# A change to a kernel

A Trainium2 kernel in Tile. Each change is traced through the code before it is run; then its result is given, and at the end why.

## The inputs

From the reference program:

~~~python
D_MODEL = 1024
BATCH = 1
SEQ = 256
DEPTH = 2
A_HEADS = 4
A_DK = 128
A_DV = 256
A_QK = A_HEADS * A_DK
A_V = A_HEADS * A_DV
GATE_SOFT_CAP = 15.0
B_HEADS = 8
B_DK = 128
B_DV = 128
B_WIDTH = B_HEADS * B_DK
CONV_K = 4
CHUNK = 64
D_FF = ((8 * D_MODEL // 3 + 255) // 256) * 256
DEEPNORM_ALPHA = (2.0 * DEPTH) ** 0.25
DEEPNORM_BETA = (8.0 * DEPTH) ** -0.25
LN_EPS = 1e-5
RMS_EPS = 1e-6
IN_SIZES = (A_QK, A_QK, A_V, A_V, A_HEADS, A_HEADS, 3 * B_WIDTH, B_WIDTH, B_HEADS, B_HEADS, D_MODEL, D_MODEL)
N_IN = sum(IN_SIZES)
SPLIT_POINTS = tuple(int(v) for v in np.cumsum(IN_SIZES)[:-1])
HEAD_DIM = 64
D_RNN = D_MODEL // 2
H_RNN = D_RNN // HEAD_DIM
RNN_BLOCK = D_RNN // H_RNN
CONV_W = 4
RG_C = 8.0
H_FOX = (D_MODEL // 2) // HEAD_DIM
FOX_W = H_FOX * HEAD_DIM
H_SB = D_MODEL // HEAD_DIM
SB_W = H_SB * HEAD_DIM
D_FF_2 = 11 * D_MODEL // 4
Q_BLOCK = 128
N_EVEN = (DEPTH + 1) // 2
N_ODD = DEPTH // 2
HY_IN = 2 * D_RNN + 3 * FOX_W + H_FOX
HY_MIX = D_RNN + FOX_W
def setup_inputs(seed=0):
    out = dict(first_inputs(seed))
    for name, value in second_inputs(seed + 1).items():
        if name != "x":
            out[name + "_2"] = value
    return out
def setup_inputs(seed=0):
    import zlib
    import numpy as np
    out = dict(_drawn_inputs(seed))
    spreads = {}
    factors = {'b_igate': 8.0,
     'g_mlstm_norm': 49.804,
     'g_gdn_norm': 8.0,
     'rg_conv_b_2': 3.22,
     'rg_gate_b_2': 23.084,
     'fox_qk_norm_2': 4.15}
    for name, (base, spread) in spreads.items():
        noise = np.random.default_rng([zlib.crc32(name.encode()), seed]).standard_normal(out[name].shape)
        drawn = base * np.exp(spread * noise) if base else spread * noise
        out[name] = jnp.asarray(drawn.astype(out[name].dtype))
    for name, factor in factors.items():
        out[name] = (out[name] * factor).astype(out[name].dtype)
    return out
~~~

## The kernel

This version passes the check below. Parts that the changes do not touch are left out, as marked.

~~~python
import math
from contextlib import ExitStack
import concourse.bass as bass
from concourse import mybir
from concourse.masks import make_identity
F32 = mybir.dt.float32
F32R = mybir.dt.float32r
BF16 = mybir.dt.bfloat16
AF = mybir.ActivationFunctionType
ALU = mybir.AluOpType
AX = mybir.AxisListType
PSUM = bass.MemoryType.PSUM
DRAM = bass.MemoryType.DRAM
P = 128
T = 256
D = 1024
KD = D // P
DFF = 2816
FFN_BLOCKS = [(512 * j, 512) for j in range(5)] + [(2560, 256)]
DEPTH = 2
ALPHA = (2.0 * DEPTH) ** 0.25
LN_EPS = 1e-5
RMS_EPS = 1e-6
NEG = -30000.0
def bc(ap, axis, n):
    a = ap.unsqueeze(axis)
    shape = list(a.shape)
    shape[axis] = n
    return a.to_broadcast(shape)
class Task:
    def __init__(self, gen):
        self.gen, self.due, self.after, self.done = gen, 0.0, (), False
class XT:
    def __init__(self, hl):
        self.hl, self.ready = hl, [None, None]
class Net:
    RAW_BUFS = 4
    W_BUFS = 8
    FFN_EXTRA = 6
    LATE = 1
    SB_EXTRA = 6
    SB_V = (1, 2)
    def __init__(self, tc, a, es):
# ... lines 44 to 48 left out
        self.cp = es.enter_context(tc.tile_pool(name="const", bufs=1))
        self.wp = es.enter_context(tc.tile_pool(name="weights", bufs=1))
        self.xp = es.enter_context(tc.tile_pool(name="xs", bufs=1))
        self.pp = es.enter_context(tc.tile_pool(name="psum", bufs=1, space=PSUM))
        self.dp = es.enter_context(tc.tile_pool(name="bounce", bufs=2, space=DRAM))
        self.x = []
        for m in range(2):
            t = self.cp.tile([P, D], F32, name=f"x{m}")
            nc.sync.dma_start(out=t, in_=a["x"][0, m * P:(m + 1) * P])
            self.x.append(t)
        self.consts()
    def spawn(self, gen):
        t = Task(gen)
        self.step(t)
        if not t.done:
            self.tasks.append(t)
        return t
    def step(self, t):
        was, self.pumping = self.pumping, True
        try:
            d = next(t.gen)
            t.after, d = d if isinstance(d, tuple) else ((), d)
            t.due = self.clock + d
        except StopIteration:
            t.done = True
        self.pumping = was
    def runnable(self, t):
        if t.after:
            if not all(o is None or o.done for o in t.after):
                return False
            t.after = ()
            t.due = max(t.due, self.clock)
        return t.due <= self.clock
    def pump(self):
        if self.pumping:
            return
        again = True
        while again:
            again = False
            for t in list(self.tasks):
                if self.runnable(t):
                    self.step(t)
                    again = True
            self.tasks = [t for t in self.tasks if not t.done]
    def wait(self, *ts):
        ts = [t for t in ts if t is not None]
        while not all(t.done for t in ts):
            self.pump()
            if all(t.done for t in ts):
                break
            self.clock = min(t.due for t in self.tasks if not t.after)
    def mm(self, out, lhsT, rhs, start=True, stop=True):
        n = 1
        for d in rhs.shape[1:]:
            n *= d
        self.clock += n * (4 if rhs.dtype == F32 else 1) / 2400.0
        self.nc.tensor.matmul(out, lhsT, rhs, start=start, stop=stop)
    def tp(self, out, src, ident=None):
        self.clock += src.shape[0] * 2 / 2400.0
        self.nc.tensor.transpose(out, src, self.ident if ident is None else ident)
    def pool(self, name, side=None):
        return self.tc.tile_pool(name=name, bufs=1, side=side, reuse_waits="tile")
    def banks(self, **n):
        self.nbanks = dict(n, pg=3)
        self.ph = self.tc.tile_pool(name="banks", bufs=1, space=PSUM, reuse_waits="tile")
        return self.ph
    def nm(self, s):
        self.n += 1
        return f"{s}_{self.n}"
    def tile(self, pool, shape, tag, bufs=1, dt=F32, pad=None):
        return pool.tile(shape, dt, tag=tag, bufs=bufs, name=self.nm(tag), padded_shape=pad)
    def ps(self, shape, tag="acc"):
        pool = self.pp if tag == "pg" else self.bp
        return self.tile(pool, shape, tag, self.nbanks[tag], pad=[P, 512] if len(shape) == 2 else None)
    def consts(self):
        nc, cp = self.nc, self.cp
        self.ident = cp.tile([P, P], F32, name="ident")
        make_identity(nc, self.ident)
        self.identr = cp.tile([P, P], F32R, name="identr")
        nc.vector.tensor_copy(self.identr, self.ident)
        self.triu = cp.tile([P, T], F32, name="triu")
        nc.vector.memset(self.triu, 1.0)
        nc.gpsimd.affine_select(self.triu, self.triu, [[1, T]], ALU.is_ge, 0.0, 0, -1)
        self.triur = cp.tile([P, T], F32R, name="triur")
# ... lines 133 to 135 left out
        with self.pool("masks") as mp:
            for name, step, cm, base in masks:
                tmp = mp.tile([P, P], F32, name=name + "_t")
                r = cp.tile([P, P], F32R, name=name)
# ... lines 140 to 143 left out
        blk = cp.tile([P, P // 16], F32, name="blk")
# ... lines 145 to 147 left out
        self.even, self.odd, self.nodd = (cp.tile([P, 1], F32, name=w) for w in ("even", "odd", "nodd"))
# ... lines 149 to 151 left out
        self.mhalf = cp.tile([P, 1], F32, name="mhalf")
        nc.vector.memset(self.mhalf, -0.5)
        self.zero = cp.tile([P, 1], F32, name="zero")
        nc.vector.memset(self.zero, 0.0)
    def wload(self, src, extra=None):
        nc = self.nc
        out = []
        kt, n = src.shape[0] // P, src.shape[1]
        src = src.rearrange("(k p) n -> p k n", p=P)
        kc = 1024 // n
        for k in range(0, kt, kc):
            w = min(kc, kt - k)
            raw = self.tile(self.wp, [P, w, n], "raw", self.RAW_BUFS, pad=[P, kc, n])
            nc.sync.dma_start(out=raw, in_=src[:, k:k + w])
            pool, bufs = extra[:2] if extra and k // kc >= extra[2] else (self.wp, self.W_BUFS)
            hi = self.tile(pool, [P, w, n], "hi", bufs, F32R, pad=[P, kc, n])
            lo = self.tile(pool, [P, w, n], "lo", bufs, F32R, pad=[P, kc, n])
            nc.scalar.copy(hi, raw)
            nc.vector.tensor_tensor(lo, raw, hi.bitcast(F32), op=ALU.subtract)
            out += [(hi[:, j], lo[:, j]) for j in range(w)]
        return out
    def ahead(self, n=None):
        n = len(self.later) if n is None else n
        self.early += [self.wload(s) for s in self.later[:n]]
        self.later = self.later[n:]
    def wfirst(self, src):
        return self.early.pop(0) if self.early else self.wload(src)
    def wsmall(self, srcs, tiles):
        nc = self.nc
        raw, hi, lo = tiles
        c = 0
        for s in srcs:
            nc.gpsimd.dma_start(out=raw[:, :, c:c + s.shape[1]], in_=s.rearrange("(k p) n -> p k n", p=P))
            c += s.shape[1]
        nc.vector.tensor_copy(hi, raw)
        nc.vector.tensor_tensor(lo, raw, hi.bitcast(F32), op=ALU.subtract)
        return [(hi[:, k], lo[:, k]) for k in range(KD)]
    def mm3(self, ps, a, b, start, stop):
        self.mm(ps, a[1], b[0], start=start, stop=False)
        self.mm(ps, a[0], b[0], start=False, stop=False)
        self.mm(ps, a[0], b[1], start=False, stop=stop)
        self.pump()
    def tok(self, xT, wk, m):
        self.wait(xT.ready[m])
        n = wk[0][0].shape[1]
        ps = self.ps([P, n], "pg")
        for k, w in enumerate(wk):
            xs = [t[:, k, m * P:(m + 1) * P] for t in xT.hl]
            self.mm3(ps, xs, w, k == 0, k == len(wk) - 1)
        return ps
    def feat(self, xT, wk, j):
        self.wait(*xT.ready)
        ps = self.ps([P, T], "pg")
        for k, w in enumerate(wk):
            ws = [t[:, j * P:(j + 1) * P] for t in w]
            self.mm3(ps, ws, [t[:, k] for t in xT.hl], k == 0, k == len(wk) - 1)
        return ps
    def feat2(self, xT, wk, j):
        self.wait(*xT.ready)
        ps = self.ps([P, 2, T], "pg")
        for i in range(2):
            for k, w in enumerate(wk):
                ws = [t[:, (j + i) * P:(j + i + 1) * P] for t in w]
                self.mm3(ps[:, i], ws, [t[:, k] for t in xT.hl], k == 0, k == len(wk) - 1)
        return ps
    def to_T(self, src, nblk, m, xT, kb, scale=None, delay=0.0, tag="tr"):
        yield delay
        for q in range(0, nblk, 4):
            nb = min(4, nblk - q)
            ps = self.ps([P, 4, P], tag)
            for j in range(nb):
                self.tp(ps[:, j], src[:, (q + j) * P:(q + j + 1) * P])
            self.split(ps[:, :nb], [t[:, kb + q:kb + q + nb, m * P:(m + 1) * P] for t in xT.hl], scale)
            yield 1.0
    def split(self, ps, out, scale=None):
        nc = self.nc
        hi, lo = out
        if scale is None:
            nc.scalar.copy(hi, ps)
            nc.vector.tensor_tensor(lo, ps, hi.bitcast(F32), op=ALU.subtract)
        else:
            nc.scalar.mul(hi, ps, scale)
            nc.vector.scalar_tensor_tensor(lo, ps, scale, hi.bitcast(F32), op0=ALU.mult, op1=ALU.subtract)
    def new_T(self, pool=None, tag="xT"):
        return XT([self.tile(pool or self.xp, [P, KD, T], tag + s, dt=F32R) for s in ("h", "l")])
    def rsqrt(self, out, v, scale=None, eps=None):
        nc = self.nc
        if scale is not None:
            nc.vector.tensor_scalar(out, v, scale, eps, op0=ALU.mult, op1=ALU.add)
        else:
            nc.vector.tensor_scalar(out, v, eps, None, op0=ALU.add)
        shape = list(out.shape)
        mh = self.mhalf[:shape[0], 0:1]
        if len(shape) == 3:
            mh = mh.unsqueeze(2)
        nc.gpsimd.tensor_tensor(out, out, mh.to_broadcast(shape), op=ALU.pow)
    def bcast_row(self, pool, src, tag, n):
        t = self.tile(pool, [P, n], tag)
        self.nc.gpsimd.dma_start(out=t, in_=src.partition_broadcast(P))
        return t
    def layernorm(self, m, g, b, fp):
        nc = self.nc
        x = self.x[m]
        st = self.tile(fp, [P, 2, 6], "lnst", 2)
        for n in range(2):
            nc.vector.bn_stats(out=st[:, n], in_=x[:, n * 512:(n + 1) * 512])
        mv = self.tile(fp, [P, 2], "lnmv", 2)
        nc.vector.bn_aggr(out=mv, in_=st)
        rs = self.tile(fp, [P, 1], "lnrs", 2)
# ... lines 261 to 265 left out
    def next_input(self, rms, fp):
        nc = self.nc
        xT = self.new_T()
        g = None if rms is None else self.bcast_row(fp, rms, "rmsg", D)
        def fill(m, delay):
            if g is None:
                xT.ready[m] = self.spawn(self.to_T(self.x[m], KD, m, xT, 0, delay=delay, tag="pg"))
                return
            xn = self.tile(self.wp, [P, D], "raw", self.RAW_BUFS)
            ms = self.tile(fp, [P, 1], "ms", 2)
            nc.scalar.activation(xn, self.x[m], AF.Square, accum_out=ms)
            self.rsqrt(ms, ms, 1.0 / D, RMS_EPS)
            for n in range(2):
                c = slice(n * 512, (n + 1) * 512)
                nc.vector.scalar_tensor_tensor(xn[:, c], self.x[m][:, c], ms, g[:, c], op0=ALU.mult, op1=ALU.mult)
            xT.ready[m] = self.spawn(self.to_T(xn, KD, m, xT, 0, delay=delay + 4.0, tag="pg"))
        return xT, fill
    def x_T(self):
        xT = self.new_T()
        for m in range(2):
            xT.ready[m] = self.spawn(self.to_T(self.x[m], KD, m, xT, 0, tag="pg"))
        return xT
    def ffn(self, xT, w_up, w_down, finish, fp):
# ... lines 289 to 292 left out
        def down(j, m, st):
            hT, dw = st
            self.wait(hT.ready[m])
            kt = FFN_BLOCKS[j][1] // P
            for k in range(kt):
                hs = [t[:, k, m * P:(m + 1) * P] for t in hT.hl]
                for n in range(2):
                    self.mm3(acc[m][n], hs, dw[n][k], j == 0 and k == 0, j == nb - 1 and k == kt - 1)
        sts = []
        for j, (c0, w) in enumerate(FFN_BLOCKS):
            gw, uw = [self.wfirst(w_up[:, c:c + w]) for c in (c0, DFF + c0)]
            hT = XT([self.tile(fp, [P, 4, T], "hT" + s, 2, F32R) for s in ("h", "l")])
            if j == 0:
                for m in range(2):
                    sg = self.tile(fp, [P, 512], "sg", 2)
# ... lines 308 to 310 left out
            else:
                for i in range(0, w // P, 2):
                    pg, pu = [self.feat2(xT, ws, i) for ws in (gw, uw)]
                    sg = self.tile(fp, [P, 2, T], "sg", 2)
# ... lines 315 to 333 left out
            def fin(m, acc):
                nonlocal nxt
                for n in range(2):
                    xs = self.x[m][:, n * 512:(n + 1) * 512]
                    nc.vector.scalar_tensor_tensor(xs, xs, ALPHA, acc[n], op0=ALU.mult, op1=ALU.add)
                self.layernorm(m, g, b, fp)
                nxt = nxt or self.next_input(rms, fp)
                nxt[1](m, 7.0)
            self.ffn(xT, a["w_ffn_up"][l], a["w_ffn_down"][l], fin, fp)
        return nxt[0]
    def first_mix(self, l, xT):
        nc, a = self.nc, self.a
        w_in = a["w_in"][l]
        with self.pool("mix") as mp, self.banks(acc=3, tr=2) as self.bp:
            num = self.tile(mp, [P, 2, D], "num")
            og = self.tile(mp, [P, 2, D], "og")
            es = ExitStack()
            pa = es.enter_context(self.pool("gdn", "right"))
            with self.pool("mlstm") as pm:
# ... lines 353 to 358 left out
                t_0 = self.spawn(self.gdn_solve(0, gt, g0, og, pa))
                self.wait(t_a)
            eb = ExitStack()
            pm = eb.enter_context(self.pool("branches"))
            haT = self.mlstm_out(l, xT, w_in, gt, num, mp, pm)
            self.wait(t_0)
            g1 = self.gdn_keys(1, xT, w_in, gt, pa)
            self.gdn_vq(1, xT, w_in, gt, g1, pa)
            t_1 = self.spawn(self.gdn_solve(1, gt, g1, og, pa))
            y = self.tile(mp, [P, KD, T], "num")
            self.branch_a(l, xT, w_in, haT, y, mp)
            hbT = self.gdn_out(l, xT, w_in, gt, og, (t_0, t_1), mp, pm)
            self.wait(t_1)
            es.close()
            with self.pool("out", "right") as pb:
# ... lines 374 to 377 left out
    def gates(self, l, xT, w_in, mp, pa, pm):
        nc, a = self.nc, self.a
        V, S = nc.vector, nc.scalar
        mm = nc.tensor.matmul
        tl = self.tile
# ... lines 383 to 401 left out
        pf = self.few(xT, wsm, pa, "k2", 3)
# ... lines 403 to 413 left out
    def few(self, xT, wk, pool, tag, bufs):
        n = wk[0][0].shape[1]
        self.wait(*xT.ready)
        ps = self.ps([n, T], "pg")
        for k, w in enumerate(wk):
            self.mm3(ps, w, [t[:, k] for t in xT.hl], k == 0, k == KD - 1)
        f = self.tile(pool, [n, T], tag, bufs, pad=[P, T])
        self.nc.vector.tensor_copy(f, ps)
        return f
    def few_rows(self, f):
        n = f.shape[0]
        pt = self.ps([P, 2, n], "tr")
        for m in range(2):
            self.tp(pt[:, m], f[:, m * P:(m + 1) * P], self.ident[:n, :n])
        return pt
    def gate_chain(self, pf, bias, sm, coef, t, mp, pm):
        nc = self.nc
        V, S, mm = nc.vector, nc.scalar, self.mm
        yield 1.0
        V.tensor_tensor(sm, self.few_rows(pf), bc(bias, 1, 2), op=ALU.add)
# ... lines 434 to 461 left out
        ar = self.tile(mp, [4, T], "ga", 6, pad=[4, 512])
# ... lines 463 to 473 left out
    def softplus(self, out, x, pool, shape):
        nc = self.nc
        t = self.tile(pool, shape, "sp_t")
        nc.vector.scalar_tensor_tensor(t, x, -1.0, x, op0=ALU.mult, op1=ALU.max)
        nc.scalar.activation(t, t, AF.Exp, scale=-1.0)
        nc.scalar.activation(t, t, AF.Ln, bias=1.0)
        nc.vector.scalar_tensor_tensor(out, x, 0.0, t, op0=ALU.max, op1=ALU.add)
    def conv2silu(self, out, ps, cw, blk, pool):
        nc = self.nc
        w = [cw[:, j * 24 + blk:j * 24 + blk + 1] for j in range(4)]
        c = self.tile(pool, [P, T], "cv", 3)
        nc.scalar.mul(c, ps, w[3])
        for s in (1, 2, 3):
            nc.vector.scalar_tensor_tensor(c[:, s:], ps[:, :T - s], w[3 - s], c[:, s:], op0=ALU.mult, op1=ALU.add)
        nc.scalar.activation(out, c, AF.Tanh, scale=0.5)
        nc.vector.scalar_tensor_tensor(out, out, 1.0, c, op0=ALU.add, op1=ALU.mult)
    def gdn_keys(self, hg, xT, w_in, gt, pa):
        tl = self.tile
        g = dict(ktok=tl(pa, [P, 2, 4, P], "ktok"), ss=tl(pa, [P, 2, 4], "ss", 2), knT=tl(pa, [P, 4, T], "knT"))
        w = self.wload(w_in[:, 4104 + 512 * hg:4104 + 512 * hg + 512])
        ts = [self.spawn(self.key_rows(g, i, self.feat(xT, w, i), gt["cw"], 8 + 4 * hg + i, pa)) for i in range(4)]
        g["keys"] = self.spawn(self.gdn_inverse(hg, gt, g, ts, pa))
        return g
    def key_rows(self, g, i, ps, cw, blk, pa):
        S = self.nc.scalar
        k2 = self.tile(pa, [P, T], "k2", 3)
        self.conv2silu(k2, ps, cw, blk, pa)
        yield 3.5
        pt = self.ps([P, 2, P], "tr")
        for m in range(2):
            self.tp(pt[:, m], k2[:, m * P:(m + 1) * P])
        S.copy(g["ktok"][:, :, i], pt)
        junk = self.tile(pa, [P, P], "junk", 1, BF16)
        for m in range(2):
            S.activation(junk, pt[:, m], AF.Square, accum_out=g["ss"][:, m, i:i + 1])
    def gdn_inverse(self, hg, gt, g, ts, pa):
        nc = self.nc
        V, S, tl, mm = nc.vector, nc.scalar, self.tile, self.mm
# ... lines 512 to 514 left out
        E = g["E"] = tl(pa, [P, 2, 4, P], "E")
        U = g["U"] = tl(pa, [P, 2, 4, P], "U")
# ... lines 517 to 551 left out
        s1 = self.dp.tile([8, 8, 16, 16], F32, name=self.nm("s1"), tag="s1")
# ... lines 553 to 571 left out
        s2 = self.dp.tile([8, 8, 2, 16, 16], F32, name=self.nm("s2"), tag="s2")
        dma(out=s2.rearrange("b s t i c -> (b s) (t i c)"), in_=db.rearrange("p t i c -> p (t i c)"))
        C = tl(pa, [P, 8, 2, 16], "C")
# ... lines 575 to 579 left out
    def gdn_vq(self, hg, xT, w_in, gt, g, pa):
        tl = self.tile
        h0 = hg * 4
        g["vt"] = tl(pa, [P, 2, 4, P], "vt")
        w = self.wload(w_in[:, 5128 + 512 * hg:5128 + 512 * hg + 512])
        ts = [self.spawn(self.value_rows(g, i, self.feat(xT, w, i), gt["cw"], 16 + h0 + i, pa)) for i in range(4)]
        g["qT"] = tl(pa, [P, 4, T], "qT")
        g["fq"] = tl(pa, [P, 2, 4], "fq", 2)
        w = self.wload(w_in[:, 3080 + 512 * hg:3080 + 512 * hg + 512])
        ts += [self.spawn(self.query_norm(g, i, self.feat(xT, w, i), gt["cw"], h0 + i, pa)) for i in range(4)]
        g["vq"] = ts
    def value_rows(self, g, i, ps, cw, blk, pa):
        v2 = self.tile(pa, [P, T], "k2", 3)
        self.conv2silu(v2, ps, cw, blk, pa)
        yield 3.5
        pt = self.ps([P, 2, P], "tr")
        for m in range(2):
            self.tp(pt[:, m], v2[:, m * P:(m + 1) * P])
        self.nc.scalar.mul(g["vt"][:, :, i], pt, 0.5)
    def query_norm(self, g, i, ps, cw, blk, pa):
        qT = g["qT"]
        self.conv2silu(qT[:, i], ps, cw, blk, pa)
        q2 = self.tile(pa, [P, T], "k2", 3)
        self.nc.scalar.activation(q2, qT[:, i], AF.Square)
        yield 4.0
        pq = self.ps([P, 2], "tr")
        for m in range(2):
            self.mm(pq[:, m:m + 1], q2[:, m * P:(m + 1) * P], self.ones[:, 0:1])
        self.nc.vector.tensor_copy(g["fq"][:, :, i], pq)
    def doubling(self, g, m, pa):
        nc = self.nc
        V, S, tl, mm = nc.vector, nc.scalar, self.tile, self.mm
# ... lines 612 to 617 left out
        Y = tl(pa, [P, 4, 32], "Yn", 2, pad=[P, 4, 64])
# ... lines 619 to 621 left out
        py = self.ps([P, 4, 16])
# ... lines 623 to 637 left out
        py = self.ps([P, 4, 32])
# ... lines 639 to 641 left out
        Y = tl(pa, [P, 4, 32], "Yn", 2, pad=[P, 4, 64])
# ... lines 643 to 662 left out
        py = self.ps([P, 4, 64])
        for i in range(4):
            mm(py[hi, i], U[lo, i, hi], c64[lo, 1, i])
        Y = tl(pa, [P, 4, 64], "Yn", 2)
# ... lines 667 to 676 left out
        V, S, tl, mm = nc.vector, nc.scalar, self.tile, self.mm
# ... lines 678 to 680 left out
        ts = [self.spawn(self.doubling(g, m, pa)) for m in range(2)]
# ... lines 682 to 739 left out
    def mlstm_v(self, xT, w_in, pm):
        nc = self.nc
        va = self.tile(pm, [P, 2, 4, T + 1], "va")
        nc.vector.memset(va[:, :, :, T:T + 1], 1.0)
        ws = [self.wfirst(w_in[:, 1024 + 512 * n:1536 + 512 * n]) for n in range(2)]
        for m in range(2):
            for n, w in enumerate(ws):
                nc.scalar.copy(va[:, m, 2 * n:2 * n + 2, :T], self.tok(xT, w, m).rearrange("p (h c) -> p h c", c=T))
        return va
    def mlstm_qk(self, xT, w_in, pm):
        qaT = self.tile(pm, [P, 4, T], "qaT")
        kaT = self.tile(pm, [P, 4, T], "kaT")
        for c0, dst, sc in ((0, qaT, P ** -0.5), (512, kaT, 1.0)):
            w = self.wload(w_in[:, c0:c0 + 512])
            for i in range(4):
                self.nc.scalar.mul(dst[:, i], self.feat(xT, w, i), sc)
        return qaT, kaT
    def mlstm(self, va, qaT, kaT, gt, num, mp, pa):
        nc = self.nc
        V, S, tl, mm = nc.vector, nc.scalar, self.tile, self.mm
# ... lines 760 to 763 left out
        for h in range(4):
# ... lines 765 to 770 left out
            W = tl(mp, [P, 384], "ga", 6, pad=[P, 512])
# ... lines 772 to 796 left out
    def gate(self, xT, wg, m, mp):
        t = self.tile(mp, [P, 512], "ga", 6)
        self.nc.scalar.activation(t, self.tok(xT, wg, m), AF.Tanh, scale=0.5)
        return t
    def mlstm_out(self, l, xT, w_in, gt, num, mp, pm):
        nc, a = self.nc, self.a
        V, tl = nc.vector, self.tile
        fh = gt["fh"]
        haT = self.new_T(pm, "haT")
        ts = []
        for n in range(2):
# ... lines 808 to 810 left out
            for m in range(2):
                t = self.gate(xT, w, m, mp)
                V.scalar_tensor_tensor(t, t, 1.0, gh, op0=ALU.add, op1=ALU.mult)
                for h in (2 * n, 2 * n + 1):
                    hs = slice(h * T, (h + 1) * T)
                    V.scalar_tensor_tensor(num[:, m, hs], num[:, m, hs], fh[:, m, h:h + 1],
                                           t[:, h * T - n * 512:(h + 1) * T - n * 512], op0=ALU.mult, op1=ALU.mult)
                ts.append(self.spawn(self.to_T(num[:, m, c], 4, m, haT, 4 * n, delay=2.6)))
        for m in range(2):
            haT.ready[m] = self.spawn(self.join(ts[m::2]))
        return haT
    def join(self, ts):
        yield tuple(ts), 0.0
    def gate2(self, xT, wg, i, mp):
        t = self.tile(mp, [P, 2, T], "ga", 6)
        self.nc.scalar.activation(t, self.feat2(xT, wg, i), AF.Tanh, scale=0.5)
        return t
    def branch_a(self, l, xT, w_in, haT, y, mp):
        nc, a = self.nc, self.a
        for n in range(2):
            wg = self.wload(w_in[:, 7192 + 512 * n:7704 + 512 * n])
            wb = self.wload(a["w_branch_a"][l][:, n * 512:(n + 1) * 512])
            for i in (0, 2):
                t = self.gate2(xT, wg, i, mp)
                j = 4 * n + i
                nc.vector.scalar_tensor_tensor(y[:, j:j + 2], t, 1.0, self.feat2(haT, wb, i), op0=ALU.add, op1=ALU.mult)
    def gdn_out(self, l, xT, w_in, gt, og, solved, mp, pm):
        nc, a = self.nc, self.a
        V, S, tl = nc.vector, nc.scalar, self.tile
# ... lines 840 to 842 left out
        hbT = self.new_T(pm, "haT")
        ts = []
        def rows(n, m, t3):
            yield (solved[n],), 0.0
            for i in range(4):
                h = 4 * n + i
                hs = slice(h * P, (h + 1) * P)
                V.scalar_tensor_tensor(og[:, m, hs], og[:, m, hs], fo[:, m, h:h + 1], t3[:, i], op0=ALU.mult, op1=ALU.mult)
            yield from self.to_T(og[:, m, n * 512:(n + 1) * 512], 4, m, hbT, 4 * n, delay=1.2)
        for n in range(2):
            w = self.wload(w_in[:, 6152 + 512 * n:6664 + 512 * n])
            for m in range(2):
                ps = self.tok(xT, w, m)
                t = tl(mp, [P, 512], "ga", 6)
                S.activation(t, ps, AF.Tanh, scale=0.5)
                V.scalar_tensor_tensor(t, t, 1.0, ps, op0=ALU.add, op1=ALU.mult)
                t3 = t.rearrange("p (h c) -> p h c", c=P)
                V.tensor_tensor(t3, t3, bc(gg, 1, 4), op=ALU.mult)
                ts.append(self.spawn(rows(n, m, t3)))
        for m in range(2):
            hbT.ready[m] = self.spawn(self.join(ts[m::2]))
        return hbT
    def branch_b(self, l, xT, w_in, hbT, y, mp, pb):
        nc, a = self.nc, self.a
        V = nc.vector
        yT = self.new_T(pb, "yT")
        wg = [self.wload(w_in[:, 8216 + 512 * n:8728 + 512 * n]) for n in range(2)]
        gs = [self.gate2(xT, wg[j // 2], 2 * (j % 2), mp) for j in range(4)]
        wb = [self.wload(a["w_branch_b"][l][:, n * 512:n * 512 + 512]) for n in range(2)]
        for j, t in enumerate(gs):
            V.scalar_tensor_tensor(t, t, 1.0, self.feat2(hbT, wb[j // 2], 2 * (j % 2)), op0=ALU.add, op1=ALU.mult)
            c = slice(2 * j, 2 * j + 2)
            V.tensor_tensor(t, t, y[:, c], op=ALU.add)
            self.split(t, [u[:, c] for u in yT.hl], 0.5)
            if j == 1:
                wo = self.wo_load(a["w_out"][l], pb, 4)
        return yT, wo
    def mix_out(self, l, yT, wo, pb):
        a, V = self.a, self.nc.vector
        g = self.bcast_row(pb, a["ln1_g"][l], "lng", D)
        b = self.bcast_row(pb, a["ln1_b"][l], "lnb", D)
        xT, fill = self.next_input(None, pb)
        def fin(m, ps):
            for n in range(2):
                xs = self.x[m][:, n * 512:(n + 1) * 512]
                V.scalar_tensor_tensor(xs, xs, ALPHA, ps[n], op0=ALU.mult, op1=ALU.add)
            self.layernorm(m, g, b, pb)
            fill(m, 7.0)
        self.mixed(yT, [(k, None) for k in range(KD)], wo, fin, 2, 2)
        return xT
    def run(self, phases, xT=None):
        self.later = phases[0][1]
        self.ahead()
        xT = xT or self.x_T()
        for i, (f, _) in enumerate(phases):
            self.later = list(phases[i + 1][1]) if i + 1 < len(phases) else []
            xT = f(xT)
    def ffn2(self, l, i, xT, rms, out=None):
        nc, a = self.nc, self.a
        with self.pool("ffn2") as fp, self.banks(acc=4, tr=1) as self.bp:
            nxt = None if out is not None else self.next_input(rms, fp)
            def fin(m, acc):
                for n in range(2):
                    c = slice(n * 512, (n + 1) * 512)
                    xs = self.x[m][:, c]
                    nc.vector.scalar_tensor_tensor(xs, acc[n], 0.5, xs, op0=ALU.mult, op1=ALU.add)
                    if nxt is None:
                        nc.sync.dma_start(out=out[0, m * P:(m + 1) * P, c], in_=xs)
                if nxt:
                    nxt[1](m, 2.0)
            self.ffn(xT, a["ffn_w_in_2"][l, i], a["ffn_w_out_2"][l, i], fin, fp)
            return nxt and nxt[0]
    def wo_load(self, w, fp, extra):
        return [self.wload(w[:, n * 512:(n + 1) * 512], (fp, extra, max(0, 8 - extra - 4 * n))) for n in range(2)]
    def mixed(self, yT, parts, wo, finish, late, first):
        self.ahead()
        ps = {}
        def run(m, n, ks):
            if (m, n) not in ps:
                ps[m, n] = self.ps([P, 512], "pg")
            for j in ks:
                k, task = parts[j]
                self.wait(task)
                self.mm3(ps[m, n], [t[:, k, m * P:(m + 1) * P] for t in yT.hl], wo[n][k], j == 0, j == KD - 1)
        order = ((0, 0), (0, 1), (1, 0), (1, 1))
        cut = KD - late
        for mn in order[:first]:
            run(*mn, range(cut))
        for j, (m, n) in enumerate(order):
            run(m, n, range(cut if j < first else 0, KD))
            if n:
                finish(m, [ps[m, 0], ps[m, 1]])
    def mixed_add(self, yT, parts, wo, rms, fp):
        xT, fill = self.next_input(rms, fp)
        def fin(m, ps):
            for n in range(2):
                xs = self.x[m][:, n * 512:(n + 1) * 512]
                self.nc.vector.tensor_tensor(xs, xs, ps[n], op=ALU.add)
            fill(m, 2.0)
        self.mixed(yT, parts, wo, fin, self.LATE, 3)
        return xT
    def pv(self, Pm, v, h, fp):
        pt = self.ps([P, 3, P], "tr")
        for j in range(3):
            self.tp(pt[:, j], Pm[:, j * P:(j + 1) * P])
        PT = self.tile(fp, [P, 3, P], "PT", 2)
        self.nc.scalar.copy(PT, pt)
        yield 1.2
        po = self.ps([P, 2, 64], "tr")
        vs = [v[:, m, h * 64:(h + 1) * 64] for m in range(2)]
        self.mm(po[:, 0], PT[:, 0], vs[0])
        self.mm(po[:, 1], PT[:, 1], vs[0], start=True, stop=False)
        self.mm(po[:, 1], PT[:, 2], vs[1], start=False, stop=True)
        return po
    def scores(self, ps, qT, kT, c, add):
        r = slice(64 * c, 64 * c + 64)
        for m, o in ((0, 0), (1, P)):
            n = (m + 1) * P
            self.mm(ps[:, o:o + n], qT[r, m * P:(m + 1) * P], kT[r, :n], start=True, stop=False)
            add(ps[:, o:o + n], m)
    def lanes(self, n, heads):
        ts = []
        for i, g in enumerate(heads):
            ts.append(self.spawn(self.chain(ts[i - n] if i >= n else None, g)))
        return ts
    def chain(self, before, g):
        yield (before,), 0.0
        yield from g
    def hybrid(self, l, xT, rms):
        nc, a, tl = self.nc, self.a, self.tile
        V, S = nc.vector, nc.scalar
        w_in = a["hy_w_in_2"][0]
        with self.pool("hyb") as fp, self.banks(z=2, tr=3) as self.bp:
            yT = self.new_T(fp, "yT")
            c = self.hy_consts(fp)
            v = tl(fp, [P, 2, 512], "v")
            ws = [self.wfirst(w_in[:, c:c + 512]) for c in (2048, 1024)]
            qk = [tl(fp, [P, 4, T], f"qkT{j}") for j in range(2)]
            ts = []
            for m in range(2):
                S.copy(v[:, m], self.tok(xT, ws[0], m))
                ts.append(self.spawn(self.qk_norm(self.tok(xT, ws[1], m), c["qkg"][:, 0:1], m, qk[0], fp)))
            xc = tl(fp, [P, 4, T], "xc")
            rc = c["rc"]
            w = self.wload(w_in[:, 0:512])
            for i in range(4):
                ps = self.feat(xT, w, i)
                S.activation(xc[:, i], ps, AF.Identity, scale=rc[:, 12 + i:13 + i], bias=rc[:, 16 + i:17 + i])
                for s in (1, 2, 3):
                    j = 3 - s
                    V.scalar_tensor_tensor(xc[:, i, s:], ps[:, :T - s], rc[:, 4 * j + i:4 * j + i + 1], xc[:, i, s:],
                                           op0=ALU.mult, op1=ALU.add)
            wf = self.wsmall([w_in[:, 2560:2568]], [tl(fp, [P, KD, 8], "f" + s, dt=d) for s, d in
                                                    (("r", F32), ("h", F32R), ("l", F32R))])
            pf = self.few(xT, wf, fp, "few", 1)
            nl = [tl(fp, [P, 2, 8], "nl" + s, dt=F32R) for s in ("h", "l")]
            t_f = self.spawn(self.fox_gates(pf, c["fb"], nl, fp))
            ga = tl(fp, [P, 4, T], "ga")
            lru = self.spawn(self.rglru(xc, c, fp))
            w = self.wload(w_in[:, 1536:2048])
            for m in range(2):
                ts.append(self.spawn(self.qk_norm(self.tok(xT, w, m), c["qkg"][:, 1:2], m, qk[1], fp)))
            yf = tl(fp, [P, 2, 512], "yf")
            self.wait(t_f, *ts)
            hs = self.lanes(3, [self.fox_head(h, qk, nl, v, yf, fp) for h in range(8)])
            fox = [self.spawn(self.pair_T(hs[2 * i:2 * i + 2], [yf[:, m, i * P:(i + 1) * P] for m in range(2)], yT, 4 + i))
                   for i in range(4)]
            w = self.wload(w_in[:, 512:1024])
            out = []
            for i in range(4):
                out.append(self.spawn(self.lru_out(i, self.feat(xT, w, i), lru, xc, ga, yT, fp)))
            parts = [(i, out[i]) for i in range(4)] + [(4 + i, fox[i]) for i in range(4)]
            return self.mixed_add(yT, parts, self.wo_load(a["hy_w_out_2"][0], fp, 2), rms, fp)
    def hy_consts(self, fp):
        nc, a, tl = self.nc, self.a, self.tile
        V = nc.vector
        rr = tl(fp, [32, P], "rr")
        for r0, nme, pat, n in ((0, "rg_conv_w_2", "j (b p) -> (j b) p", 16), (20, "rg_gate_b_2", "j (b p) -> (j b) p", 8)):
            nc.gpsimd.dma_start(out=rr[r0:r0 + n], in_=a[nme][0].rearrange(pat, p=P))
        for r0, nme in ((16, "rg_conv_b_2"), (28, "rg_lambda_2")):
            nc.gpsimd.dma_start(out=rr[r0:r0 + 4], in_=a[nme][0].rearrange("(b p) -> b p", p=P))
        pc = self.ps([P, 32], "tr")
        self.tp(pc, rr, self.ident[:32, :32])
        c = dict(rc=tl(fp, [P, 32], "rc"), hb=tl(fp, [P, 8], "hb"), sp4=tl(fp, [P, 4], "sp4"), nsp4=tl(fp, [P, 4], "nsp4"),
                 gw=tl(fp, [P, 2, 4, P], "gw"), qkg=tl(fp, [P, 2], "qkg"))
        rc, gw, qkg = c["rc"], c["gw"], c["qkg"]
        V.tensor_copy(rc, pc)
        V.tensor_scalar(c["hb"], rc[:, 20:28], 0.5, None, op0=ALU.mult)
        sp = tl(fp, [P, 4], "sp")
        nl = tl(fp, [P, 4], "nl")
        V.tensor_scalar(nl, rc[:, 28:32], -1.0, None, op0=ALU.mult)
        self.softplus(sp, nl, fp, [P, 4])
        V.tensor_scalar(c["sp4"], sp, 4.0, None, op0=ALU.mult)
        V.tensor_scalar(c["nsp4"], sp, -4.0, None, op0=ALU.mult)
        nc.gpsimd.memset(gw, 0.0)
        for g in range(2):
            for h in range(2):
                r = slice(64 * h, 64 * h + 64)
                src = a["rg_gate_w_2"][0, g].rearrange("(b c) i j -> c i b j", c=2)[h]
                nc.gpsimd.dma_start(out=gw[r, g, :, r], in_=src)
        for j in range(2):
            for h in range(2):
                nc.gpsimd.dma_start(out=qkg[64 * h:64 * h + 64, j:j + 1],
                                    in_=a["fox_qk_norm_2"][0, j].rearrange("(d o) -> d o", o=1))
        V.tensor_scalar(qkg[:, 0:1], qkg[:, 0:1], 0.125, None, op0=ALU.mult)
        c["fb"] = self.bcast_row(fp, a["fox_fgate_b_2"][0], "fb", 8)
        return c
    def fox_gates(self, pf, fb, nl, fp):
        V = self.nc.vector
        nlf = self.tile(fp, [P, 2, 8], "nlf")
        yield 1.0
        V.tensor_tensor(nlf, self.few_rows(pf), bc(fb, 1, 2), op=ALU.add)
        V.tensor_scalar(nlf, nlf, -1.0, None, op0=ALU.mult)
        self.softplus(nlf, nlf, fp, [P, 2, 8])
        V.tensor_copy(nl[0], nlf)
        V.tensor_tensor(nl[1], nlf, nl[0].bitcast(F32), op=ALU.subtract)
    def qk_norm(self, ps, g, m, nT, fp):
        nc, tl = self.nc, self.tile
        sq = tl(fp, [P, 8, 64], "sq", 2)
        p3 = ps.rearrange("p (h c) -> p h c", c=64)
        nc.scalar.activation(sq, p3, AF.Square)
        st = tl(fp, [P, 8], "qst", 2)
        nc.vector.tensor_reduce(st, sq, axis=AX.X, op=ALU.add)
        self.rsqrt(st, st, 1.0 / 64, RMS_EPS)
        nc.vector.tensor_tensor(sq, p3, bc(st, 2, 64), op=ALU.mult)
        yield 4.0
        pt = self.ps([P, 4, P], "tr")
        sf = sq.rearrange("p h c -> p (h c)")
        for i in range(4):
            self.tp(pt[:, i], sf[:, i * P:(i + 1) * P])
        nc.scalar.mul(nT[:, :, m * P:(m + 1) * P], pt, g)
        yield 1.0
    def fox_head(self, h, qk, nl, v, yf, fp):
        nc, tl, mm = self.nc, self.tile, self.mm
        V, S = nc.vector, nc.scalar
        pz = self.ps([P, 384], "z")
        def add(ps, m):
            for t in nl:
                mm(ps, t[:, 0, h:h + 1].to_broadcast([P, P]), self.triur[:, :(m + 1) * P], start=False, stop=False)
                if m:
                    mm(ps[:, P:], t[:, 1, h:h + 1].to_broadcast([P, P]), self.triur[:, :P], start=False, stop=False)
            mm(ps[:, m * P:], self.identr, self.neg_l, start=False, stop=True)
        self.scores(pz, qk[0][:, h // 2], qk[1][:, h // 2], h % 2, add)
        mx = tl(fp, [P, 2], "mx", 3)
        sm = tl(fp, [P, 2], "smx", 3)
        Pm = tl(fp, [P, 384], "Pm", 3)
        for m, (o, n) in enumerate(((0, P), (P, T))):
            V.tensor_reduce(mx[:, m:m + 1], pz[:, o:o + n], axis=AX.X, op=ALU.max, negate=True)
        for m, (o, n) in enumerate(((0, P), (P, T))):
            S.activation(Pm[:, o:o + n], pz[:, o:o + n], AF.Exp, bias=mx[:, m:m + 1], accum_out=sm[:, m:m + 1])
        V.reciprocal(sm, sm)
        yield 2.6
        po = yield from self.pv(Pm, v, h, fp)
        V.tensor_tensor(yf[:, :, h * 64:(h + 1) * 64], po, bc(sm, 2, 64), op=ALU.mult)
    def pair_T(self, heads, ys, yT, kb):
        yield tuple(heads), 0.6
        pt = self.ps([P, 2, P], "tr")
        for m in range(2):
            self.tp(pt[:, m], ys[m])
        self.split(pt.rearrange("p m t -> p (m t)"), [t[:, kb] for t in yT.hl])
        yield 1.0
    def rglru(self, xc, c, fp):
        nc, tl, mm = self.nc, self.tile, self.mm
        V, S = nc.vector, nc.scalar
        aa = tl(fp, [P, 4, T], "aa")
        bb = tl(fp, [P, 4, T], "bb")
        gw, hb, sp4, nsp4 = (c[k] for k in ("gw", "hb", "sp4", "nsp4"))
        yield 2.0
        for i in range(4):
            tr = tl(fp, [P, T], "tr_", 2)
            ps = self.ps([P, 2, T], "tr")
            for g in range(2):
                mm(ps[:, g], gw[:, g, i], xc[:, i])
            S.activation(tr, ps[:, 0], AF.Tanh, scale=0.5, bias=hb[:, i:i + 1])
            ti = tl(fp, [P, T], "ti", 2)
            S.activation(ti, ps[:, 1], AF.Tanh, scale=0.5, bias=hb[:, 4 + i:5 + i])
            V.scalar_tensor_tensor(xc[:, i], ti, 1.0, xc[:, i], op0=ALU.add, op1=ALU.mult)
            S.activation(aa[:, i], tr, AF.Exp, scale=nsp4[:, i:i + 1], bias=nsp4[:, i:i + 1])
            S.activation(bb[:, i], tr, AF.Tanh, scale=sp4[:, i:i + 1], bias=sp4[:, i:i + 1])
            S.activation(tr, aa[:, i], AF.Square)
            V.scalar_tensor_tensor(bb[:, i], tr, 1.0, bb[:, i], op0=ALU.add, op1=ALU.mult)
            yield 2.0
        S.activation(bb, bb, AF.Sqrt, scale=0.25)
        yield 2.0
        for i in range(4):
            V.tensor_tensor(bb[:, i], bb[:, i], xc[:, i], op=ALU.mult)
            V.tensor_tensor_scan(xc[:, i], aa[:, i], bb[:, i], 0.0, op0=ALU.mult, op1=ALU.add)
            yield 1.0
    def lru_out(self, i, ps, lru, xc, ga, yT, fp):
        nc = self.nc
        V, S = nc.vector, nc.scalar
        g2 = self.tile(fp, [P, T], "g2", 2)
# ... lines 1135 to 1137 left out
        S.activation(g2, g2, AF.Tanh, scale=math.sqrt(2.0 / math.pi))
        V.scalar_tensor_tensor(ga[:, i], g2, 1.0, ps, op0=ALU.add, op1=ALU.mult)
        yield (lru,), 0.0
        V.scalar_tensor_tensor(ga[:, i], xc[:, i], 0.5, ga[:, i], op0=ALU.mult, op1=ALU.mult)
        self.split(ga[:, i], [t[:, i] for t in yT.hl])
        yield 1.0
    def stick(self, l, xT, rms):
        nc, a, tl = self.nc, self.a, self.tile
        V, S = nc.vector, nc.scalar
        w_in = a["sb_w_qkv_2"][0]
        with self.pool("stick") as fp, self.banks(z=2, tr=3) as self.bp:
            self.tc.keep_in_program_order(S.preload_act_table_set("natural_log_exp_and_others"))
            yT = self.new_T(fp, "yT")
            one = tl(fp, [P, T], "one")
            V.memset(one, 1.0)
            v = tl(fp, [P, 2, D], "v")
            wv, wq = [self.wfirst(w_in[:, c:c + 512]) for c in (2048, 0)]
            wk = self.wload(w_in[:, 1024:1536], (fp, self.SB_EXTRA, 0))
            for m in range(2):
                S.copy(v[:, m, :512], self.tok(xT, wv, m))
            wv = self.wload(w_in[:, 2560:])
            heads, parts = [], []
            for hc in range(2):
                for i in range(4):
                    pr = 4 * hc + i
                    if pr in self.SB_V:
                        m = self.SB_V.index(pr)
                        S.copy(v[:, m, 512:], self.tok(xT, wv, m))
                        if m:
                            wq2 = self.wload(w_in[:, 512:1024], (fp, self.SB_EXTRA, 2))
                    if pr == 4:
                        wq, wk = wq2, self.wload(w_in[:, 1536:2048])
                    qT = tl(fp, [P, T], "qT", 3)
                    kT = tl(fp, [P, T], "kT", 3)
                    S.mul(qT, self.feat(xT, wq, i), 0.125)
                    S.copy(kT, self.feat(xT, wk, i))
                    ys = tl(fp, [P, 2, 2, 64], "ys", 3)
                    for c in range(2):
                        before = heads[-3] if len(heads) > 2 else None
                        heads.append(self.spawn(self.chain(before, self.stick_head(2 * pr + c, qT, kT, v, ys, one, fp))))
                    parts.append((pr, self.spawn(self.pair_T(heads[-2:], [ys[:, m].rearrange("p c d -> p (c d)")
                                                                         for m in range(2)], yT, pr))))
            return self.mixed_add(yT, parts, self.wo_load(a["sb_w_out_2"][0], fp, self.SB_EXTRA), rms, fp)
    def stick_head(self, h, qT, kT, v, ys, one, fp):
        nc, tl, mm = self.nc, self.tile, self.mm
        V, S = nc.vector, nc.scalar
        yield 0.6
        pz = self.ps([P, 384], "z")
        def add(ps, m):
            mm(ps[:, m * P:], self.identr, self.neg_ls, start=False, stop=True)
        self.scores(pz, qT, kT, h % 2, add)
        t = tl(fp, [P, 384], "t", 3)
        S.activation(t, pz, AF.Abs)
        S.activation(t, t, AF.Exp, scale=-1.0)
        S.activation(t, t, AF.Ln, bias=1.0)
        V.scalar_tensor_tensor(t, pz, 0.0, t, op0=ALU.max, op1=ALU.add)
        R = tl(fp, [P, 384], "R", 3)
# ... lines 1195 to 1200 left out
        po = yield from self.pv(R, v, h, fp)
        V.tensor_copy(ys[:, :, h % 2], po)
def program(net, a, out):
    up = lambda w: [w[:, :512], w[:, DFF:DFF + 512]]
    mix = lambda l: [a["w_in"][l][:, 1024 + 512 * n:1536 + 512 * n] for n in range(2)]
    phases = []
    for l in range(DEPTH):
        rms = a["ffn_norm_2"][0, 0] if l == DEPTH - 1 else None
        phases.append((lambda x, l=l: net.first_mix(l, x), mix(l)))
        phases.append((lambda x, l=l, rms=rms: net.first_ffn(l, x, rms), up(a["w_ffn_up"][l])))
    for l in range(DEPTH):
        w = [up(a["ffn_w_in_2"][l, i]) for i in range(2)]
        phases.append((lambda x, l=l: net.ffn2(l, 0, x, a["mix_norm_2"][l]), w[0]))
        if l % 2 == 0:
            hw = a["hy_w_in_2"][0]
            phases.append((lambda x, l=l: net.hybrid(l, x, a["ffn_norm_2"][l, 1]), [hw[:, 2048:2560], hw[:, 1024:1536]]))
        else:
            sw = a["sb_w_qkv_2"][0]
            phases.append((lambda x, l=l: net.stick(l, x, a["ffn_norm_2"][l, 1]), [sw[:, 2048:2560], sw[:, :512]]))
        if l < DEPTH - 1:
            phases.append((lambda x, l=l: net.ffn2(l, 1, x, a["ffn_norm_2"][l + 1, 0]), w[1]))
        else:
            phases.append((lambda x, l=l: net.ffn2(l, 1, x, None, out), w[1]))
    return phases
def tile_net(tc, a, out):
    with ExitStack() as es:
        net = Net(tc, a, es)
        net.run(program(net, a, out))
_INS = ["x", "w_in", "b_igate", "b_fgate", "g_mlstm_norm", "conv_w", "a_log", "dt_bias", "g_gdn_norm", "w_branch_a",
        "w_branch_b", "w_out", "ln1_g", "ln1_b", "w_ffn_up", "w_ffn_down", "ln2_g", "ln2_b", "ffn_norm_2",
        "ffn_w_in_2", "ffn_w_out_2", "mix_norm_2", "hy_w_in_2", "rg_conv_w_2", "rg_conv_b_2", "rg_gate_w_2",
        "rg_gate_b_2", "rg_lambda_2", "fox_fgate_b_2", "fox_qk_norm_2", "hy_w_out_2", "sb_w_qkv_2", "sb_w_out_2"]
_OUTS = [((1, 256, 1024), "float32")]
def kernel(**inputs):
# ... lines 1235 to 1240 left out
    for name in _INS:
        arr = _np.ascontiguousarray(inputs[name])
        arrays[f"in_{name}_dram"] = arr
        args[name] = nc.dram_tensor(f"in_{name}_dram", arr.shape, mybir.dt.from_np(arr.dtype), kind="ExternalInput").ap()
    shape, dtype = _OUTS[0]
    out = nc.dram_tensor("out_0_dram", shape, mybir.dt.from_np(_np.dtype(dtype)), kind="ExternalOutput").ap()
    with _tile.TileContext(nc, schedule_with_timeline_sim=True) as tc:
        tile_net(tc, args, out)
    r = _run(nc, [arrays], core_ids=[0])
    return r.results[0]["out_0_dram"]
~~~

## The check

Each version is built for the chip and then run in the instruction-level simulator with its race detector on. The run must end, and the outputs must be finite and agree with the reference within bounds. A version can fail by a data race, a semaphore race, a deadlock, NaN or inf, wrong values, a read of memory that it has not written, or a refusal by the build. The simulator fills memory that was never written with NaN and refuses most reads of bytes that still belong to an earlier tile. Tile gives a tile its slot at its first write; tiles of one tag take their slots in the order in which the code first writes them, while other ready work may be reordered; a deadlock over slots is found when the kernel is built.

## Change 1, to the kernel above

~~~diff
--- before.py
+++ after.py
@@ -976,12 +976,18 @@
             yT = self.new_T(fp, "yT")
             c = self.hy_consts(fp)
             v = tl(fp, [P, 2, 512], "v")
-            ws = [self.wfirst(w_in[:, c:c + 512]) for c in (2048, 1024)]
+            ws = [self.wfirst(w_in[:, c:c + 512]) for c in (1024, 1536)]
+            wf = self.wsmall([w_in[:, 2560:2568]], [tl(fp, [P, KD, 8], "f" + s, dt=d) for s, d in
+                                                    (("r", F32), ("h", F32R), ("l", F32R))])
             qk = [tl(fp, [P, 4, T], f"qkT{j}") for j in range(2)]
             ts = []
             for m in range(2):
-                S.copy(v[:, m], self.tok(xT, ws[0], m))
-                ts.append(self.spawn(self.qk_norm(self.tok(xT, ws[1], m), c["qkg"][:, 0:1], m, qk[0], fp)))
+                for j in range(2):
+                    ts.append(self.spawn(self.qk_norm(self.tok(xT, ws[j], m), c["qkg"][:, j:j + 1], m, qk[j], fp)))
+            pf = self.few(xT, wf, fp, "few", 1)
+            nl = [tl(fp, [P, 2, 8], "nl" + s, dt=F32R) for s in ("h", "l")]
+            ts.append(self.spawn(self.fox_gates(pf, c["fb"], nl, fp)))
+            yf = tl(fp, [P, 2, 512], "yf")
             xc = tl(fp, [P, 4, T], "xc")
             rc = c["rc"]
             w = self.wload(w_in[:, 0:512])
@@ -992,21 +998,16 @@
                     j = 3 - s
                     V.scalar_tensor_tensor(xc[:, i, s:], ps[:, :T - s], rc[:, 4 * j + i:4 * j + i + 1], xc[:, i, s:],
                                            op0=ALU.mult, op1=ALU.add)
-            wf = self.wsmall([w_in[:, 2560:2568]], [tl(fp, [P, KD, 8], "f" + s, dt=d) for s, d in
-                                                    (("r", F32), ("h", F32R), ("l", F32R))])
-            pf = self.few(xT, wf, fp, "few", 1)
-            nl = [tl(fp, [P, 2, 8], "nl" + s, dt=F32R) for s in ("h", "l")]
-            t_f = self.spawn(self.fox_gates(pf, c["fb"], nl, fp))
+                if i == 0:
+                    self.wait(*ts)
+                    hs = self.lanes(3, [self.fox_head(h, qk, nl, v, yf, fp) for h in range(8)])
+            fox = [self.spawn(self.pair_T(hs[2 * i:2 * i + 2], [yf[:, m, i * P:(i + 1) * P] for m in range(2)], yT, 4 + i))
+                   for i in range(4)]
             ga = tl(fp, [P, 4, T], "ga")
             lru = self.spawn(self.rglru(xc, c, fp))
-            w = self.wload(w_in[:, 1536:2048])
+            w = self.wload(w_in[:, 2048:2560])
             for m in range(2):
-                ts.append(self.spawn(self.qk_norm(self.tok(xT, w, m), c["qkg"][:, 1:2], m, qk[1], fp)))
-            yf = tl(fp, [P, 2, 512], "yf")
-            self.wait(t_f, *ts)
-            hs = self.lanes(3, [self.fox_head(h, qk, nl, v, yf, fp) for h in range(8)])
-            fox = [self.spawn(self.pair_T(hs[2 * i:2 * i + 2], [yf[:, m, i * P:(i + 1) * P] for m in range(2)], yT, 4 + i))
-                   for i in range(4)]
+                S.copy(v[:, m], self.tok(xT, w, m))
             w = self.wload(w_in[:, 512:1024])
             out = []
             for i in range(4):
@@ -1213,7 +1214,7 @@
         phases.append((lambda x, l=l: net.ffn2(l, 0, x, a["mix_norm_2"][l]), w[0]))
         if l % 2 == 0:
             hw = a["hy_w_in_2"][0]
-            phases.append((lambda x, l=l: net.hybrid(l, x, a["ffn_norm_2"][l, 1]), [hw[:, 2048:2560], hw[:, 1024:1536]]))
+            phases.append((lambda x, l=l: net.hybrid(l, x, a["ffn_norm_2"][l, 1]), [hw[:, 1024:1536], hw[:, 1536:2048]]))
         else:
             sw = a["sb_w_qkv_2"][0]
             phases.append((lambda x, l=l: net.stick(l, x, a["ffn_norm_2"][l, 1]), [sw[:, 2048:2560], sw[:, :512]]))
~~~

### Trace

1. The diff, hunk by hunk.
   - Hunk 1, top: `ws` now takes columns 1024 and 1536 in place of 2048 and 1024. `wsmall` moves up (tags fr, fh, fl). The `m` loop spawns four `qk_norm` tasks (tags sq, qst; PSUM pg, tr) into `qk[0]` and `qk[1]`. `few`, `nl`, `fox_gates` and `yf` move above the `xc` loop. `S.copy(v[:, m], ...)` leaves this place.
   - Hunk 2, conv loop: `if i == 0:` now waits on `ts` and spawns the eight `fox_head` tasks there (PSUM z, tr). The `pair_T` tasks are spawned after the loop.
   - Hunk 2, lower: the load of 2048:2560 and `S.copy(v[:, m], self.tok(xT, w, m))` now follow the `rglru` spawn.
   - Hunk 3, `program`: the phase's prefetch list becomes 1024:1536 and 1536:2048.

2. Prefetch against use. `ahead` loads the list in order, and `wfirst` pops index 0. The list is [1024, 1536] and the calls ask for (1024, 1536). Each weight meets its own columns: q first, then k. In `qk_norm`, gain `c["qkg"][:, j:j + 1]` with j = 0 is the scaled q gain and writes `qk[0]`; j = 1 writes `qk[1]`. Names and columns agree.

3. Can four `qk_norm` tasks overrun the two `sq` slots? The first step of each writes `sq`, then does `yield 4.0`; the transposes that read `sq` come in the next step. Between two spawns there is a whole `tok`: 8 k-tiles times 3 matmuls of 512 columns, 24 * 512 / 2400 = 5.12 on the clock, with `self.pump()` after each k. Task 0 (m=0, j=0) falls due 4.0 after its spawn, so it emits its transposes during the second `tok`. When task 2 first writes `sq`, the readers of task 0's tile are already in the code's order. At the last trip (m=1, j=1), task 1's readers have gone out likewise. No slot cycle arises.

4. Who writes `nl`, `qk` and `yf` before the heads read them? `ts` holds four `qk_norm` tasks and the `fox_gates` task, five in all, and `self.wait(*ts)` runs at `i == 0` before `self.lanes(...)`. `fox_gates` writes `nl[0]` and `nl[1]` by its end. `pf` comes from `few` after `wf` is built by `wsmall`. `yf` is written by the heads themselves, and `pair_T` begins with `yield tuple(heads), 0.6`, so it reads only after both heads are done. These operands are ordered by the wait line and by `after`.

5. Who writes `v`, and when do the heads read it? Writer: `S.copy(v[:, m], self.tok(xT, w, m))`, the only write to `v` in `hybrid`, now below the `xc` loop, below the `fox` spawns, below the `rglru` spawn and below `w = self.wload(w_in[:, 2048:2560])`. Reader: in `pv`, `vs = [v[:, m, h * 64:(h + 1) * 64] for m in range(2)]` followed by `self.mm(po[:, 0], PT[:, 0], vs[0])`. Question: does any head reach that line while the main code is still inside the `xc` loop? Nothing in `chain` or `fox_head` names a task for `v`: `chain` yields `(before,), 0.0`, and the delays in `fox_head` and `pv` are plain numbers. Only the clock could hold the heads back, so it must be run by hand.

6. Clock by hand. Let 0 be the clock at the spawn of the heads. `lanes(3, ...)`: heads 0, 1, 2 get `before` None, so they are runnable at the next pump; head 3 waits for head 0.
   - Trip i = 1, k = 0 of `feat`: three F32R matmuls of 256 columns, 3 * 256 / 2400 = 0.32, then `self.pump()`. Clock 0.32.
   - Head 0's step: `scores` on F32 `qT`/`kT` counts 4 per column: 128 * 4 / 2400 = 0.21 and 256 * 4 / 2400 = 0.43. The gate and mask matmuls are F32R: for m = 0, two of 128 plus one of 128, 0.16; for m = 1, two of 256, two of 128 and one of 128, about 0.37 (`add` uses `mm = self.mm`, so these count). Sum about 1.17. Clock 1.49, due 1.49 + 2.6 = 4.09.
   - Heads 1 and 2 in the same pump: clock 2.66 (due 5.26), then 3.83 (due 6.43).
   - k = 1: clock 4.15, past 4.09. Head 0 enters `pv`: three transposes of 128 * 2 / 2400, 0.32 in all, the `PT` copy, then `yield 1.2`. Clock 4.47, due 5.67.
   - k = 2, 3: 4.79, 5.11. k = 4: 5.43, head 1 enters `pv`, clock 5.75. The `again` loop pumps once more, 5.75 is past 5.67, and head 0 steps on to `po`.

   So head 0 emits its three matmuls on `v[:, 0, 0:64]` and `v[:, 1, 0:64]` at k = 4 of trip i = 1. Trips i = 2 and i = 3 are still to come, 2.56 each and more with head work, so more heads read `v` too.

7. Could the dependency tracker repair this? It orders accesses by the order in which the code issues them. The matmul on `v` is issued first and the copy into `v` later, so the later copy is at most made to wait on the read. No earlier write to `v` exists; `v = tl(fp, [P, 2, 512], "v")` writes nothing, and Tile gives the slot only at a first write. The read therefore meets bytes never written under this name, or bytes that still belong to an earlier tile. The Trainium skill's overview states that the engines are parallel and synchronise only through semaphores, so no engine order could supply the missing data either; the producer simply is not in front of the reader.

8. Remaining places, briefly. `V.scalar_tensor_tensor` on `xc` with `ps` from pg takes one tensor from PSUM, within the PSUM page's one-PSUM-input limit for VectorE. `rglru` is spawned after the full `xc` loop, so all four `xc[:, i]` are written first. The last trip of `lru_out` keeps its `lru` dependency; part of its body is left out and does not bear on `v`. PSUM banks remain z=2, tr=3, pg=3, eight in all.

9. Weighing. Prefetch columns, `sq` slots, `nl`, `qk` and `yf` close. The fault is `v`: head 0's `po` matmul is placed by the deterministic clock before any copy into `v`, independent of engine timing. NaN in the output would only follow from that read, and a race is not the case because the order read-then-write is kept. The forecast is that the check first meets a read of memory that was not written or still holds another tile's data.

Verdict before the run: it reads memory that it has not written, or goes out of bounds (chance of passing: 3 in 100).

### Result

The version read memory that it had not written, or went out of bounds.

~~~text
RuntimeError: Attempt to read data for sbuf tensor v_2246_14200 (id: 1810) accessed memory that's potentially conflicting with
  - sg_2195_13984 (line 119, 
~~~

## Trying a fix

Steps 5 and 6 found it: `v_2246_14200` is `v`, read by a head's `pv` before its copy; `sg_2195_13984` is an earlier tile's name, and the message is cut there. A repair must hold `pv` until both copies are emitted, while scores and softmax stay early.

~~~diff
--- before.py
+++ after.py
@@ -989,4 +989,5 @@
             ts.append(self.spawn(self.fox_gates(pf, c["fb"], nl, fp)))
             yf = tl(fp, [P, 2, 512], "yf")
+            vr = Task(None)
             xc = tl(fp, [P, 4, T], "xc")
             rc = c["rc"]
@@ -1001,5 +1002,5 @@
                 if i == 0:
                     self.wait(*ts)
-                    hs = self.lanes(3, [self.fox_head(h, qk, nl, v, yf, fp) for h in range(8)])
+                    hs = self.lanes(3, [self.fox_head(h, qk, nl, v, vr, yf, fp) for h in range(8)])
             fox = [self.spawn(self.pair_T(hs[2 * i:2 * i + 2], [yf[:, m, i * P:(i + 1) * P] for m in range(2)], yT, 4 + i))
                    for i in range(4)]
@@ -1009,4 +1010,5 @@
             for m in range(2):
                 S.copy(v[:, m], self.tok(xT, w, m))
+            vr.done = True
             w = self.wload(w_in[:, 512:1024])
             out = []
@@ -1074,5 +1076,5 @@
         nc.scalar.mul(nT[:, :, m * P:(m + 1) * P], pt, g)
         yield 1.0
-    def fox_head(self, h, qk, nl, v, yf, fp):
+    def fox_head(self, h, qk, nl, v, vr, yf, fp):
         nc, tl, mm = self.nc, self.tile, self.mm
         V, S = nc.vector, nc.scalar
@@ -1093,5 +1095,7 @@
             S.activation(Pm[:, o:o + n], pz[:, o:o + n], AF.Exp, bias=mx[:, m:m + 1], accum_out=sm[:, m:m + 1])
         V.reciprocal(sm, sm)
-        yield 2.6
+        yield (vr,), 2.6
+        if h < 3:
+            yield 1.3 * h
         po = yield from self.pv(Pm, v, h, fp)
         V.tensor_tensor(yf[:, :, h * 64:(h + 1) * 64], po, bc(sm, 2, 64), op=ALU.mult)
~~~

`vr.done` turns true only after both copies into `v`, so every `pv` read follows its writer. Three parked heads hold the three `Pm` and `smx` tiles, but no PSUM bank. Released together they would crowd the two `PT` slots; the delays 0, 1.3 and 2.6 spread them. No `wait` on a parked head comes before the release. A slot cycle with `rglru` over `tr` is the remaining risk, and looks small. Chance of passing: 88 in 100.

The patched version passed the check.

The run confirms the gate on `vr`, a cure; it was not run on a chip. The stagger of `1.3 * h` came in the same try, so no run shows that it was needed. Given up: the `pv` of heads 0 to 2 no longer overlaps the conv loop, and heads 3 to 7 start only after the copies of `v`. Moving the load and copies of `v` above the loop was another place to mend.

## Why change 1 failed

Tile orders accesses as the code issues them, so a later copy cannot feed an earlier read. The rule comes from step 7 of the trace. Before the change both copies into `v` stood before `self.lanes`, which ordered every head's `pv` behind them. The code settles that a chip would be harmed, since no write to `v` precedes the matmul; not run there.

The trace in hindsight. Step 6 decided it, with step 5 naming the writer and reader; both hold. Step 7 left open whether the bytes were unwritten or an earlier tile's; the message settles the latter, an `sg` tile. Step 8 set aside the unprinted body of `lru_out`. The trace named no second fault, and the patched version showed none.

To carry over. When a change moves a tile's writer below the spawn of generator tasks that read it, look for an explicit task dependency on that write; without one, a delay on the simulated clock is enough only if the code issues the write before the reading step comes due, so run the clock to the first reading step.
